# A change to a kernel

A Trainium2 kernel in raw Bass. Each change is traced through the code before it is run; then its result is given, and at the end why.

## The inputs

From the reference program:

~~~python
D_MODEL = 1024
BATCH = 1
SEQ = 512
DEPTH = 2
CTX_LEN = 256
GRID_W = 64
EPS = 1e-6
A_WIDTH = D_MODEL // 4
A_HEADS = 4
A_HEAD_DIM = A_WIDTH // A_HEADS
CHUNK = 128
B_WIDTH = D_MODEL // 2
B_HEADS = 4
B_V_DIM = B_WIDTH // B_HEADS
B_QK_DIM = B_V_DIM // 2
ROPE_AXIS_DIM = B_QK_DIM // 2
ROPE_THETA = 10000.0
Q_BLOCK = 128
C_WIDTH = D_MODEL // 4
C_CONV = 31
MIX_WIDTH = A_WIDTH + B_WIDTH + C_WIDTH
QK_COLS = B_HEADS * 2 * B_QK_DIM
COL_A = 0
COL_Q = COL_A + 2 * A_WIDTH
COL_K = COL_Q + QK_COLS
COL_V = COL_K + QK_COLS
COL_C = COL_V + B_WIDTH
IN_COLS = COL_C + 2 * C_WIDTH
D_FF = ((8 * D_MODEL // 3 + 127) // 128) * 128
FFN_CONV = 3
F32 = jnp.float32
HEAD_DIM = 64
A_HEADS_2 = 8
A_KV_HEADS = 2
A_GROUP = A_HEADS_2 // A_KV_HEADS
B_HEADS_2 = 8
NA_ROWS = 8
NA_COLS = 16
MLA_HEADS = 16
MLA_Q_LORA = 768
MLA_KV_LORA = 256
MLA_NOPE_DIM = 64
MLA_ROPE_DIM = 32
MLA_V_DIM = 64
D_FF_2 = 2816
CONV_WIDTH = 3
N_MOD = 6
DEEPNORM_ALPHA = (2 * DEPTH) ** 0.25
def setup_inputs(seed=0):
    out = dict(first_inputs(seed))
    for name, value in second_inputs(seed + 1).items():
        if name != "x":
            out[name + "_2"] = value
    return out
def setup_inputs(seed=0):
    import zlib
    import numpy as np
    out = dict(_drawn_inputs(seed))
    spreads = {}
    factors = {'ln_v_g': 3.447,
     'ln_v_b': 7.989,
     'b_s': 7.976,
     'q_norm_g': 6.572,
     'k_norm_g': 6.123,
     'subln_g': 2.703,
     'conv_b': 8.0,
     'ln_c_g': 4.355,
     'ln_c_b': 8.0,
     'ffn_conv_b': 5.193,
     'ctx_2': 8.0,
     'c_ctx_2': 4.069,
     'l0_q_gain_2': 8.0,
     'l0_k_gain_2': 8.0,
     'l0_rpb_2': 6.536,
     'l0_ln1_b_2': 2.817,
     'l0_conv_b_2': 8.0,
     'l0_ln2_b_2': 2.819,
     'l1_cq_gain_2': 8.0,
     'l1_ckv_gain_2': 8.0,
     'l1_w_uq_2': 5.805,
     'l1_ln1_b_2': 2.945,
     'l1_conv_b_2': 36.073,
     'l1_ln2_b_2': 2.876}
    for name, (base, spread) in spreads.items():
        noise = np.random.default_rng([zlib.crc32(name.encode()), seed]).standard_normal(out[name].shape)
        drawn = base * np.exp(spread * noise) if base else spread * noise
        out[name] = __import__('jax').numpy.asarray(drawn.astype(out[name].dtype))
    for name, factor in factors.items():
        out[name] = (out[name] * factor).astype(out[name].dtype)
    return out
~~~

## The kernel

This version passes the check below. Parts that the changes do not touch are left out, as marked.

~~~python
import math
from contextlib import ExitStack, contextmanager
import numpy as np
import concourse.bass as bass
from concourse import mybir
ALU = mybir.AluOpType
ACT = mybir.ActivationFunctionType
AX = mybir.AxisListType
F32 = mybir.dt.float32
F32R = mybir.dt.float32r
P = 128
D = 1024
DC = D // P
LAT, CTX = 512, 256
TOK = LAT + CTX
NTC = TOK // P
# ... lines 17 to 20 left out
KMAX = HFF
# ... lines 22 to 26 left out
LOG_EXP, SILU = "natural_log_exp_and_others", "silu_and_others"
# ... lines 28 to 60 left out
    def __init__(self, name, w, kc, cols, toks, k0=0, m=P, regular=False):
        self.name, self.w, self.kc, self.cols, self.toks, self.k0, self.m = name, w, kc, cols, toks, k0, m
        self.regular = regular
        self.n = len(cols)
        self.t0 = None
# ... lines 66 to 68 left out
def build(nc, d, out):
    lin = []
    def add(*a, **k):
        x = Linear(*a, **k)
        x.t0 = sum(y.n for y in lin)
        lin.append(x)
        return x
    layers = []
    for blk in range(2):
        for l in range(2):
            L = {"blk": blk, "l": l, "T": LAT if l else TOK}
# ... lines 80 to 90 stand in the diff
                p = f"l{l}_"
# ... lines 92 to 100 stand in the diff
                    uq, ukv = d["l1_w_uq_2"], d["l1_w_ukv_2"]
                    q_nope = lambda p: add("q_nope", uq, 6, [[(96 * h, 64) for h in (2 * p, 2 * p + 1)]], [LAT])
# ... lines 103 to 126 left out
    with ctx:
# ... lines 128 to 136 left out
        def bank(name):
            return ctx.enter_context(nc.psum_tensor(name, [P, 1024], F32))
        X = place("X", [P, DC, TOK])
        hh0 = at[0]
        HH = place("HH", [P, DC, TOK], F32R)
        HL = place("HL", [P, DC, TOK], F32R)
        big0 = at[0]
        BIG = place("BIG", [P, 22 * TOK])
        big = lambda c: BIG[:, c * TOK:(c + 1) * TOK]
# ... lines 146 to 152 left out
        SPH = [place(f"SPH{i}", [P, KMAX, P], F32R) for i in range(2)]
        SPL = [place(f"SPL{i}", [P, KMAX, P], F32R) for i in range(2)]
# ... lines 155 to 157 left out
        VT = place("VT", [P, NTC, 512])
        TMP = [place(f"TMP{i}", [P, TOK]) for i in range(3)]
        CST = place("CST", [P, CONST_COLS])
        PCOL = place("PCOL", [P, 2, P])
        MODS = [place(f"MOD{i}", [P, 2, 48]) for i in range(2)]
        MUL = place("MUL", [P, 2, 2, DC])
# ... lines 164 to 171 left out
        IDENT, BONES = CST[:, 0:128], CST[:, 128:130]
# ... lines 173 to 202 left out
        HHF = place("HHF", [P, DC, TOK], F32, hh0)
# ... lines 204 to 215 left out
        VV = HHF[:, 0:3, LAT:TOK]
        QRP = [HLF[:, 2 * i:2 * i + 2, LAT:TOK] for i in range(2)]
        VTP = [X[:, 3 * i:3 * i + 3, LAT:TOK] for i in range(2)]
        assert 12 * LAT * 4 + 4 * TOK * 4 + 6 * LAT * 4 + 6 * TOK * 4 <= 22 * TOK * 4
        PS = [bank(f"PS{i}") for i in range(4)]
        LIN = PS[0:2]
        STAT, AUX = PS[2], PS[3]
        biasd = nc.dram_tensor("bias_rows", (64, 120 * 32), F32, kind="Internal").ap()
# ... lines 224 to 226 left out
            hi_ready = sem("hi_ready")
            lo_ready = sem("lo_ready")
            tile_done = sem("tile_done")
            tile_free = sem("tile_free")
# ... lines 231 to 238 left out
            act_step = sem("act_step")
# ... lines 240 to 249 left out
            row_ready = sem("row_ready")
            mod_cols = sem("mod_cols")
# ... lines 252 to 254 left out
            mod_copied = sem("mod_copied")
# ... lines 256 to 263 left out
            rs_free = sem("rs_free")
# ... lines 265 to 282 left out
            turned = sem("turned")
# ... lines 284 to 321 left out
            norm_used = sem("norm_used")
# ... lines 323 to 325 left out
            stat_read = sem("stat_read")
            half_written = sem("half_written")
            half_read = sem("half_read")
# ... lines 329 to 332 left out
            conv_scaled = sem("conv_scaled")
            conv_ready = sem("conv_ready")
            gated = sem("gated")
            mixed_hi = sem("mixed_hi")
# ... lines 337 to 357 left out
            def one(self, sem, at=None):
                if at is None:
                    self.made[sem] = self.made.get(sem, 0) + 1
                    at = self.made[sem]
                self.last = (sem, at)
                return 1
        PARAMS = {}
        for li, L in enumerate(layers):
# ... lines 366 to 392 left out
        def par(li, n, c=0, parts=slice(0, P)):
            part, r = PARAMS[li][0][n]
            return PCOL[parts, part, r + c:r + c + 1]
# ... lines 396 to 414 left out
            return MOD_BLOCKS[half, name, j] if li < 3 else ()
# ... lines 416 to 428 stand in the diff
            return len(STAT_USES) * li + STAT_USES.index(name)
        def half_use(li, name):
            return len(HALF_USES) * li + HALF_USES.index(name)
        def norm_at(li, name):
            return len(NORMS) * li + NORMS.index(name)
# ... lines 434 to 454 left out
        def mod_columns(n0, n1):
            return AUX[:, 256 + n0:256 + n1]
        lead_next = {x.t0 + x.n: y.lead for x, y in zip(lin, lin[1:])}
# ... lines 458 to 469 left out
        def by_columns(x, c):
            if 6 <= c < 10:
                inner = x[:, 0:LAT].rearrange("p (r c) -> p r c", c=GRID_W)[:, :, 8:56]
                return [(slice(0, 384), inner.rearrange("p r (u c) -> p u r c", u=3)),
                        (slice(384, LAT), grid_block(x[:, 0:LAT], 3)), (slice(LAT, TOK), x[:, LAT:TOK])]
            return [(slice(0, LAT), x[:, 0:LAT].rearrange("p (r u c) -> p u r c", u=4, c=16)), (slice(LAT, TOK), x[:, LAT:TOK])]
# ... lines 476 to 486 left out
        def attention_groups(L):
            blk, l = L["blk"], L["l"]
            halves = [slice(0, 64), slice(64, 128)]
            groups = []
            seqs = [(0, LAT, 0, NTC)] + ([(LAT, CTX, LAT // P, CTX // P)] if l == 0 else [])
            def add_group(kind, seq, **k):
# ... lines 493 to 499 stand in the diff
                                  v=[lambda j, h=h: VT[:, j, h * P:(h + 1) * P]], rows=[slice(0, P)], dst=4 + h)
            elif l == 0:
                slots = ["T0", "T1", 5, "H4", "H5", "H6"]
# ... lines 503 to 506 left out
                for p in range(4):
                    for seq in seqs:
                        add_group("plain" if seq[0] else "near", seq if seq[0] else (0, LAT, 0, 4), pair=p,
                                  slots=[0, 1] + ([5 + p, 9 + p] if p else ["H7", "L7"]) + ["T0", "T1", "T2", 5],
                                  maps=[(big(6 + p), big(10 + p), halves[e]) for e in range(2)],
                                  v=[lambda j, c=64 * (2 * p + e): VTB[:, j, c:c + 64] for e in range(2)], rows=halves, dst=4 + p)
            else:
                slots = ["T0", "T1", "T2", "E0", "E1", "E2"]
# ... lines 515 to 518 left out
        before = dict(steps=0, rounds=0, act=0, dve=0, halves=0, pool=0, weighed=0)
        read = [(0, 0), (0, 0)]
        class Attention:
            def __init__(self, L):
                self.diff, self.mla = L["blk"] == 0, L["blk"] == 1 and L["l"] == 1
                self.lag = 3 if self.diff else 2
                self.base = dict(before)
                self.steps = []
# ... lines 527 to 532 stand in the diff
                        if n % 4 > 0 and n // 4 < 7:
                            self.tiles[n] = L["heads"][n // 4 + 1][n % 4 - 1]
                count = dict(rounds=before["rounds"], act=before["act"], dve=before["dve"])
                self.turned, self.copied = {}, {}
# ... lines 537 to 551 left out
                    return r
                def turn_v(p):
# ... lines 554 to 559 stand in the diff
                    if 0 <= m < len(self.steps):
                        G, blocks = self.steps[m]
                        chunks = [(e, j, b) for e in range(len(G["v"])) for j in range(G["nj"]) for b in range(len(blocks))]
                        size = 3 if len(chunks) == 6 else 4
                        parts = [chunks[k:k + size] for k in range(0, len(chunks), size)]
# ... lines 565 to 571 stand in the diff
                        if r["kind"] == "p":
                            for e in range(2):
                                if self.diff or any(f == e for f, _, _ in r["chunks"]):
# ... lines 575 to 582 left out
            def closes(self, n):
                return self.steps[n][1][-1] % 2 == 1
# ... lines 585 to 592 left out
            def slot(self, n, e):
                slots = self.steps[n][0]["slots"]
# ... lines 595 to 636 left out
        for L in layers:
# ... lines 638 to 648 left out
        def shaped(x, like):
            n = len(like.shape)
            if n == 2:
                return x
            if n == 3:
                return x.rearrange("p (r c) -> p r c", c=like.shape[2])
            return x.rearrange("p (r g c) -> p r g c", g=like.shape[2], c=like.shape[3])
# ... lines 656 to 765 left out
            def attention(A):
                if A.mla:
                    for p in range(2):
                        pool.wait_ge(S.hd_ready, 1)
                        rope_pair(p)
                for n, (G, blocks) in enumerate(A.steps):
                    nk = G["nj"] * P
                    for e in range(2):
                        if A.weighed_by_pool(n, e):
                            pool.wait_ge(S.r_pool, A.by_pool[n] - (1 if G["kind"] == "near" and e == 0 else 0))
                            for b in range(len(blocks)):
                                ex = A.slot(n, e)[:, b * nk:(b + 1) * nk]
                                last = pool.tensor_scalar(ex, ex, inverse_col(n, e, b), None, ALU.mult)
                            last.then_inc(S.pool_weighed, 1)
                    if A.mla and n % 4 == 1 and 1 <= n // 4 < 7:
                        p = n // 4 + 1
                        pool.wait_ge(S.hd_ready, p // 2 + 1)
                        pool.wait_ge(S.s_done, A.side(4 * (p - 1), 0))
                        rope_pair(p)
# ... lines 785 to 859 left out
        def _(pe):
# ... lines 861 to 864 left out
            def mm(o, a, b, start, stop):
                return pe.matmul(o, a, b, start=start, stop=stop)
# ... lines 867 to 871 left out
            def keep_clock(n, bank):
                for _ in range(n):
                    mm(bank[:, 0:P], IDENT, IDENT, True, True)
            def tile(t, kc, toks, hi, lo, out=None, mid=None, chunk=None, spare=False):
                slot = t % 2
                pe.wait_ge(S.hi_ready, t + 1)
                if t >= 2 and not spare:
                    pe.wait_ge(S.tile_free, t if out is not None else t - 1)
# ... lines 880 to 888 left out
                pe.wait_ge(S.lo_ready, t + 1)
                for a, n in spans(toks):
# ... lines 891 to 896 stand in the diff
                    pe.wait_ge(S.hi_ready, t + 1)
                    if positive(t - 1):
                        pe.wait_ge(S.tile_free, t - 1)
                    pe.wait_ge(S.lo_ready, t + 1)
# ... lines 901 to 932 left out
            def turn_row(g):
                pe.wait_ge(S.row_ready, g - 7)
                for i in range(2):
                    n = 2 * g + i
                    last = mm(mod_columns(2 * n, 2 * n + 2), MROW[g % 2][:, i * P:(i + 1) * P], PAIRS, True, True)
                return last
# ... lines 939 to 953 left out
            def mixer_job(li, L, job):
# ... lines 955 to 969 left out
                elif kind == "mean":
                    use_stat(li, job)
                    if name == "G":
                        pe.wait_ge(S.tile_free, L["w_in"].t0 + 10)
# ... lines 974 to 985 left out
                elif kind == "turn":
                    use_stat(li, job)
                    if name[0] == "G":
# ... lines 989 to 995 stand in the diff
                    last.then_inc(S.stat_written, 1)
                elif kind == "gate":
                    c = int(name)
                    pe.wait_ge(S.half_read, half_use(li, "w_s") + 1)
# ... lines 1000 to 1005 left out
            def turn_tokens(j0, n, first):
                pe.wait_ge(S.x_landed[j0 > 0], 16 * first)
# ... lines 1008 to 1021 left out
            def norm_parts(toks, center, chunk, full=True, summed=False):
                def statistics(n, grp):
                    e, cols, _ = norm_cols(n, toks, full)
# ... lines 1025 to 1107 left out
            def attention(A, L):
# ... lines 1109 to 1113 left out
                def turn(r):
                    bank_free(r)
                    bank = turn_bank(r)
                    if r["kind"] == "p":
# ... lines 1118 to 1128 left out
                                pe.wait_ge(S.dve_weighed, A.by_dve[m])
                        for k, (e, j, b) in enumerate(r["chunks"]):
# ... lines 1131 to 1140 stand in the diff
                    ring = 2 if A.mla else 3
                    at = G["q0"] + blocks[0] * P
# ... lines 1143 to 1166 left out
                        pe.wait_ge(S.tile_free, max(x.t0 for x in L["heads"][p][:2]) + 1)
# ... lines 1168 to 1180 left out
                def values(r):
# ... lines 1182 to 1198 left out
                    for j in range(G["nj"]):
                        for e, rows in enumerate(G["rows"]):
                            last = mm(turn_bank(r)[rows, 0:256], G["v"][e](G["j0"] + j), PTR[:, NTC * e + j, at:at + 256],
                                      j == 0, j == G["nj"] - 1)
                    last.then_inc(S.t_done, 1)
# ... lines 1204 to 1216 stand in the diff
                        x = A.tiles[n]
                        hi, lo = (CQH, CQL) if x.kc == 6 else (CKH, CKL)
                        tile(x.t0, x.kc, x.toks[0], hi, lo, STAT)
                    if A.mla:
# ... lines 1221 to 1227 stand in the diff
                    if not A.mla:
                        for r in rr[2:]:
# ... lines 1230 to 1234 left out
            def turn_rows(n):
# ... lines 1236 to 1239 left out
                pe.transpose(par_bank(n)[:, 0:rows], PSTG[n % 2][0:rows, :], IDENT[0:rows, 0:rows]).then_inc(S.par_turned, w.one(S.par_turned))
            def lam_sums(o):
                pe.wait_ge(S.lam_in, w.seen(S.lam_in))
                mm(o, ONES[0:64, 0:1].to_broadcast([64, P]), LAM[0:64, 0:2], True, True).then_inc(S.lam_done, w.one(S.lam_done))
            turn_rows(0)
            for li, L in enumerate(layers):
# ... lines 1246 to 1288 left out
                if blk == 0:
                    def also(j):
# ... lines 1291 to 1294 left out
                        for job in END.get(j, ()):
                            mixer_job(li, L, job)
# ... lines 1297 to 1302 stand in the diff
                        for i in VALUES_AT.get(j, ()):
                            pe.wait_ge(S.tile_free, L["w_in"].t0 + i + 1)
# ... lines 1305 to 1309 left out
                        if 0 <= i < 5:
                            if i:
                                pe.wait_ge(S.sum_read, i)
# ... lines 1313 to 1325 stand in the diff
                    head_sums, head_spread = norm_parts(T, False, big)
                    m0 = w.made.get(S.rs_done, 0)
                    def head_norm(n):
# ... lines 1329 to 1331 left out
                            head_sums(m0 + n, (4 + n,))
# ... lines 1333 to 1339 stand in the diff
                else:
# ... lines 1341 to 1401 left out
        def _(act):
# ... lines 1403 to 1409 left out
            def split(t, s, kc):
                slot = s % 2
                act.wait_ge(S.slab_landed[slot], 16 * slabs_of[t])
                if t >= 2:
                    act.wait_ge(S.tile_done, t - 1)
                act.activation(SPH[slot][:, 0:kc, :], RAW[slot][:, 0:kc, :], ACT.Copy).then_inc(S.hi_ready, 1)
            def split_next(t):
                split(t + 1, t + 1, kc_of[t + 1])
# ... lines 1418 to 1518 left out
            def make_h_normed(T, li, k):
                for c in range(DC):
# ... lines 1521 to 1523 left out
                    for n, (a, m) in enumerate(spans(T)):
                        act.wait_ge(*w.last)
                        act.activation(TMP[c % 2][:, a:a + m], X[:, c, a:a + m], ACT.Identity, scale=MUL[:, k, n, c:c + 1],
                                       bias=MODS[li % 2][:, n, 24 * k + c:24 * k + c + 1]).then_inc(S.act_step, w.one(S.act_step))
# ... lines 1528 to 1545 left out
            def mix(c, src, toks):
                act.wait_ge(S.mix_in, w.seen(S.mix_in))
                act.wait_ge(*w.last)
                act.activation(HH[:, c, 0:toks], src[:, 0:toks], ACT.Copy).then_inc(S.mix_hi, w.one(S.mix_hi))
            def read_turns(dsts, n):
                for dst, cnt in dsts:
                    act.wait_ge(S.turned, w.seen(S.turned))
                    ps = (STAT, AUX)[turns[0] % 2]
                    turns[0] += 1
# ... lines 1555 to 1561 stand in the diff
                    if r["kind"] == "p":
                        m = r["step"]
                        at = A.ring_cols(m)
                        size = at.stop - at.start
                        for e, js, k in strips(r):
                            src = bank[:, k * P:k * P + len(js) * size].rearrange("p (j n) -> p j n", n=size)
# ... lines 1568 to 1575 stand in the diff
                            last = act.activation(big(c)[:, A.out_cols(r["step"])], bank[:, 0:256], ACT.Copy)
                        else:
                            for cols, dst in A.out_parts(r["step"], HH, c):
# ... lines 1579 to 1589 left out
                def read_tile(n):
                    x, p = A.tiles[n], n // 4 + 1
                    split_next(x.t0)
                    act.wait_ge(S.tile_done, x.t0 + 1)
# ... lines 1594 to 1605 left out
                for n in range(A.n):
                    early = [r for r in A.rounds[n][:2] if r["act"] and r["kind"] == "p"]
                    late = [r for r in A.rounds[n][2:] if r["act"] and r["kind"] == "p"]
# ... lines 1609 to 1620 left out
                    if A.mla:
                        read_outs(n)
                    for r in late:
# ... lines 1624 to 1629 stand in the diff
                if not A.mla:
                    read_outs(A.n - 1)
# ... lines 1632 to 1638 left out
            for li, L in enumerate(layers):
                blk, l, T = L["blk"], L["l"], L["T"]
                if li == 0:
                    act.wait_ge(S.par_copied, 1)
                    act.wait_ge(*w.last)
                    act.activation(SC[:, :, :].rearrange("p c n -> p n c"), PCOL[:, 1, 0:32].rearrange("p (n c) -> p n c", c=DC), ACT.Silu)\
                        .then_inc(S.act_step, w.one(S.act_step))
# ... lines 1646 to 1684 left out
                if blk == 0:
# ... lines 1686 to 1700 left out
                    def read_stat(job, dst):
                        act.wait_ge(S.stat_written, stat_use(li, job) + 1)
                        nj = NTC if job[5] == "V" else T // P
                        act.activation(dst, STAT[:, 0:nj * P].rearrange("p (j n) -> p j n", n=P), ACT.Copy).then_inc(S.stat_read, 1)
                    def turned_g(c):
                        return big(2 + c)[:, 0:T].rearrange("p (j n) -> p j n", n=P)
                    def turned_v(c):
                        return VT[:, :, c * P:(c + 1) * P]
                    def gated_hi(c):
                        act.wait_ge(S.gated, 2 * li + c + 1)
                        act.activation(HH[:, c, 0:T], big(c)[:, 0:T], ACT.Copy).then_inc(S.mixed_hi, 1)
                    def early(j):
# ... lines 1713 to 1716 left out
                        if j in (13, 14):
                            read_stat(f"turn G{j - 13}", turned_g(j - 13))
                        if j == 18:
# ... lines 1720 to 1735 stand in the diff
                        act.wait_ge(*w.last)
                        ps = LIN[s % 2][:, 0:toks]
                        if 4 <= c < 12:
                            name = f"{'K' if c >= 8 else 'Q'}{c % 4}"
                            square_of(name, [LIN[s % 2]])
                            act.activation(big(c)[:, 0:toks], ps, ACT.Identity, scale=par(li, "kg" if c >= 8 else "qg"))\
                                .then_inc(S.tile_free, w.one(S.tile_free, t + 1))
                        else:
                            act.activation(big(c)[:, 0:toks], ps, ACT.Gelu_apprx_tanh if c < 4 else ACT.Copy)\
                                .then_inc(S.tile_free, w.one(S.tile_free, t + 1))
# ... lines 1746 to 1754 left out
                        if j == 12:
                            for n in range(2):
                                act.wait_ge(S.gmlp_scaled, 2 * li + n + 1)
                                act.activation(big(2 + n)[:, 0:T], big(2 + n)[:, 0:T], ACT.Identity, bias=par(li, "vb", n)).then_inc(S.gmlp_ready, 1)
# ... lines 1759 to 1774 stand in the diff
                        mix(2 + c, big(4 + c), T)
                elif l == 0:
                    def evac(j, t, s):
                        c = L["order"][j]
                        act.wait_ge(S.tile_done, t + 1)
                        act.wait_ge(*w.last)
                        if c < 6:
                            act.activation(big(c), LIN[s % 2][:, 0:TOK], ACT.Copy).then_inc(S.tile_free, w.one(S.tile_free, t + 1))
                        else:
# ... lines 1784 to 1786 left out
                            last.then_inc(S.tile_free, w.one(S.tile_free, t + 1))
                        i = j + 1 - QK_AT
                        if 0 <= i < 5:
                            if i >= 2:
                                act.wait_ge(S.norm_used, norms_end + i - 1)
# ... lines 1792 to 1933 left out
        def _(dve):
# ... lines 1935 to 1949 left out
            def split(t, slot, kc):
                dve.wait_ge(S.hi_ready, t + 1)
                dve.tensor_tensor(SPL[slot][:, 0:kc, :], RAW[slot][:, 0:kc, :], SPH[slot][:, 0:kc, :].bitcast(F32),
                                  ALU.subtract).then_inc(S.lo_ready, 1)
# ... lines 1954 to 1966 left out
                def add(k):
                    dve.wait_ge(S.sq_part, w.seen(S.sq_part, 2 if k == 1 else 1))
                    dve.wait_ge(*w.last)
                    dve.tensor_tensor(TMP[2][:, 0:toks], TMP[2][:, 0:toks], TMP[k % 2][:, 0:toks], ALU.add)\
                        .then_inc(S.sq_added, w.one(S.sq_added))
# ... lines 1972 to 2062 left out
            def fold_norm(li, k, g, b):
                for n in range(conds_of(li, 24 * k)):
                    scale, shift = MUL[:, k, n, :], MODS[li % 2][:, n, 24 * k:24 * k + 8]
# ... lines 2066 to 2071 left out
            def make_h(toks, normed, which, A, B, before=None):
# ... lines 2073 to 2085 left out
                for c in range(DC):
# ... lines 2087 to 2089 left out
                    src = X[:, c, 0:toks]
# ... lines 2091 to 2108 left out
            def rope(x, mask, cos, sin, tmp):
                dve.wait_ge(*w.last)
                dve.stream_shuffle(tmp[:, 0:LAT], x, mask).then_inc(S.dve_step, w.one(S.dve_step))
                dve.wait_ge(*w.last)
                dve.tensor_tensor(tmp[:, 0:LAT], tmp[:, 0:LAT], sin, ALU.mult).then_inc(S.dve_step, w.one(S.dve_step))
# ... lines 2114 to 2120 stand in the diff
                    if r["kind"] == "p":
                        at = A.ring_cols(r["step"])
                        size = at.stop - at.start
                        for e, js, k in strips(r):
                            src = bank[:, k * P:k * P + len(js) * size].rearrange("p (j n) -> p j n", n=size)
# ... lines 2126 to 2132 left out
                def maxima(n, late=()):
                    G, blocks = A.steps[n]
                    u = blocks[0]
                    if G["kind"] == "near" and u == 0:
                        dve.wait_ge(S.bias_landed[G["pair"] % 2], 512 * (G["pair"] // 2 + 1))
# ... lines 2138 to 2191 left out
                def read_outs(n):
                    for r in A.rounds[n]:
# ... lines 2194 to 2199 stand in the diff
                    if A.mla:
                        for r in early:
# ... lines 2202 to 2221 left out
                    if n + 1 < len(A.steps):
                        maxima(n + 1, late)
                        late = ()
                    if n < len(A.steps):
                        invert(n, 0)
                    if A.diff and 1 <= n <= len(A.steps):
# ... lines 2228 to 2233 stand in the diff
            def residual(x, which, T, summed=False, squared=False, then=None):
# ... lines 2235 to 2237 left out
                def evac(j, t, s):
                    dve.wait_ge(S.tile_done, t + 1)
# ... lines 2240 to 2302 left out
            def modulation(li, raw, m0, m1, which, done):
                part, r = PARAMS[li][0]["b"]
                MOD = MODS[li % 2]
                for n in range(2):
                    k = (m1 if conds_of(li, m1) > n else 16) - m0
                    dve.wait_ge(*w.last)
                    dve.tensor_tensor(MOD[:, n, m0:m0 + k], raw.rearrange("p (m v) -> p v m", v=2)[:, n, 0:k], PCOL[:, part, r + m0:r + m0 + k], ALU.add)\
                        .then_inc(S.dve_step, w.one(S.dve_step))
                dve.wait_ge(*w.last)
                for k in which:
                    for n in range(conds_of(li, 24 * k)):
                        sc = MOD[:, n, 24 * k + 8:24 * k + 16]
                        step = done if k == which[-1] and n == conds_of(li, 24 * k) - 1 else S.dve_step
                        dve.wait_ge(*w.last)
                        if li < 2:
                            pt, r = PARAMS[li][0][("g1", "g2")[k]]
                            dve.scalar_tensor_tensor(out=MUL[:, k, n, :], in0=sc, scalar=1.0, in1=PCOL[:, pt, r:r + 8], op0=ALU.add, op1=ALU.mult)\
                                .then_inc(step, w.one(step))
                        else:
                            dve.tensor_scalar(MUL[:, k, n, :], sc, 1.0, None, ALU.add).then_inc(step, w.one(step))
                dve.wait_ge(*w.last)
            for li, L in enumerate(layers):
# ... lines 2325 to 2351 left out
                if blk == 0:
# ... lines 2353 to 2394 left out
                        dve.wait_ge(S.tile_free, L["w_in"].t0 + L["order"].index(c) + 1)
# ... lines 2396 to 2403 left out
                    def scale(name, gain, done):
                        inverse_made(name)
                        for n, c in enumerate(norm_chunks(name)):
                            dve.scalar_tensor_tensor(out=big(c)[:, 0:T], in0=big(c)[:, 0:T], scalar=par(li, gain, n), in1=inverse_place(li, name)[:, 0:T], op0=ALU.mult, op1=ALU.mult)\
                                .then_inc(done, w.one(done))
                        dve.wait_ge(*w.last)
                        dve.memset(SM[:, 13:14], 0.0).then_inc(S.norm_used, w.one(S.norm_used))
                    def gate(c):
                        nj = T // P
# ... lines 2413 to 2419 left out
                    def mixed_lo(c, src):
                        dve.wait_ge(S.mixed_hi, 4 * li + (0, 1, 6, 7).index(c) + 1)
                        dve.wait_ge(*w.last)
                        dve.tensor_tensor(HL[:, c, 0:T], src[:, 0:T], HH[:, c, 0:T].bitcast(F32), ALU.subtract)\
                            .then_inc(S.mix_ready, w.one(S.mix_ready))
                    def finish(j):
# ... lines 2426 to 2443 left out
                        if j == 9:
                            dve.wait_ge(S.half_written, half_use(li, "w_s") + 1)
                            dve.wait_ge(*w.last)
                            dve.tensor_copy(WST[:, :, :], AUX[:, 512:512 + 4 * P].rearrange("p (h n) -> p h n", h=4)).then_inc(S.half_read, w.one(S.half_read))
                        if j == 10:
# ... lines 2449 to 2463 stand in the diff
                        c = grp[0]
                        dve.wait_ge(*w.last)
                        dve.scalar_tensor_tensor(out=big(c)[:, 0:T], in0=big(c)[:, 0:T], scalar=par(li, "sub"), in1=RS[:, 0:T], op0=ALU.mult, op1=ALU.mult)\
# ... lines 2467 to 2470 left out
                elif l == 0:
                    def gain(i):
# ... lines 2473 to 2475 left out
                        dve.scalar_tensor_tensor(out=big(c)[:, 0:TOK], in0=big(c)[:, 0:TOK], scalar=par(li, "kg" if c == 4 else "qg"), in1=TMP[i % 2][:, :], op0=ALU.mult, op1=ALU.mult)\
                            .then_inc(S.norm_used, w.one(S.norm_used))
# ... lines 2478 to 2517 left out
                            dve.wait_ge(S.tile_free, L["w_in"].t0 + 3)
# ... lines 2519 to 2656 left out
~~~

## The check

Each version is built for the chip and then run in the instruction-level simulator with its race detector on. The run must end, and the outputs must be finite and agree with the reference within bounds. A version can fail by a data race, a semaphore race, a deadlock, NaN or inf, wrong values, a read of memory that it has not written, or a refusal by the build. The simulator fills memory that was never written with NaN and refuses most reads of bytes that still belong to an earlier tile. The race detector takes semaphore waits and drains, with what follows from them, as order. Queue order serves between TensorE's matmuls and transposes, except in the row-tile case below; on another engine it does not order a compute instruction's write after an earlier compute instruction's read, whatever the distance. It also counts as data races, when nothing orders them, two engines on one PSUM bank and 32-partition quadrant, reads included; two matmuls from different row tiles of one tiling mode into one bank and quadrant; and two Pool instructions in which different Q7 cores both read or both write the same 16 partitions, the cores being counted from each operand's start partition. A wait on an engine's compute instruction covers its earlier compute instructions. Most reads of SBUF or PSUM bytes last written under another tensor's name are refused, padding included.

## Change 1, to the kernel above

~~~diff
--- before.py
+++ after.py
@@ -80,11 +80,12 @@
             T = L["T"]
             if blk == 0:
                 src = {n: d[n][l] for n in ("w_mod", "w_in", "w_out", "w_gate", "w_val", "w_down")}
-                order = [16, 17, 18, 19, 8, 9, 10, 11, 2, 3, 0, 1, 4, 5, 6, 7, 12, 13, 14, 15]
+                order = [16, 17, 18, 19, 8, 9, 10, 11, 2, 3, 0, 1, 4, 5, 6, 7, 12, 13, 14]
                 wide = set(range(8, 16))
                 L["order"] = order
                 L["w_in"] = add("w_in", src["w_in"], DC, [m * P for m in order],
                                 [TOK if m in wide else T for m in order])
+                L["late"], L["late_chunk"] = add("late", src["w_in"], DC, [15 * P], [TOK]), 15
                 gate, val = (src["w_gate"], 0), (src["w_val"], 0)
                 down, wout, L["w_ada"] = src["w_down"], src["w_out"], src["w_mod"]
             else:
@@ -92,9 +93,10 @@
                 gate, val = (d[p + "w_up_2"], 0), (d[p + "w_up_2"], FFC * P)
                 down, wout, L["w_ada"] = d[p + "w_down_2"], d[p + "w_out_2"], d[p + "w_ada_2"]
                 if l == 0:
-                    order = [5, 14, 15, 16, 17, 4, 0, 1, 2, 3, 10, 11, 12, 13, 6, 7, 8, 9]
+                    order = [5, 14, 15, 16, 17, 4, 0, 1, 2, 3, 10, 11, 12, 13, 6, 7, 8]
                     L["order"] = order
-                    L["w_in"] = add("w_in", d["l0_w_in_2"], DC, [m * P for m in order], [TOK] * 18)
+                    L["w_in"] = add("w_in", d["l0_w_in_2"], DC, [m * P for m in order], [TOK] * 17)
+                    L["late"], L["late_chunk"] = add("late", d["l0_w_in_2"], DC, [9 * P], [TOK]), 9
                 else:
                     L["w_in"] = add("w_in", d["l1_w_in_2"], DC, [6 * P, 7 * P, [(1024, 32)] * 4] + [m * P for m in range(6)],
                                     [TOK] * 3 + [LAT] * 6)
@@ -416,13 +418,13 @@
         def conds_of(li, m):
             return 1 if li % 2 and m >= 16 else 2
         STAT_USES = ["sum K0", "sum K1", "sum K2", "sum K3", "mean G", "sum G", "turn G0", "sum Q0", "turn G1", "sum Q1", "gate 0",
-                     "sum Q2", "gate 1", "sum Q3", "mean C", "sum C", "turn V0", "turn V1", "turn V2", "turn V3"]
+                     "sum Q2", "gate 1", "sum Q3", "mean C", "sum C", "turn V0"]
         HALF_USES = ["w_s"]
         NORMS = ["K0", "K1", "K2", "K3", "G", "Q0", "Q1", "Q2", "Q3", "C"]
         SQUARES = ["K0", "K1", "K2", "K3", "G", "G", "Q0", "Q1", "Q2", "Q3", "C", "C"]
         MID = {5: ["sum K0"], 6: ["sum K1"], 7: ["sum K2"], 8: ["sum K3"], 9: ["w_s"], 10: ["mean G"], 11: ["sum G"],
-               13: ["turn G0"], 14: ["turn G1"], 15: ["gate 0"], 16: ["gate 1"], 17: ["mean C"], 18: ["sum C"], 19: ["turn V1"]}
-        END = {13: ["sum Q0"], 14: ["sum Q1"], 15: ["sum Q2"], 16: ["sum Q3"], 18: ["turn V0"], 19: ["turn V2"]}
+               13: ["turn G0"], 14: ["turn G1"], 15: ["gate 0"], 16: ["gate 1"], 17: ["mean C"], 18: ["sum C"]}
+        END = {13: ["sum Q0"], 14: ["sum Q1"], 15: ["sum Q2"], 16: ["sum Q3"], 18: ["turn V0"]}
         TAPS_AT = [{4: 7, 5: 5, 6: 5, 7: 5, 8: 5, 9: 5, 10: 5, 11: 6, 12: 5, 13: 4, 14: 4, 15: 3, 16: 3},
                    {4: 8, 5: 6, 6: 6, 7: 5, 8: 3, 9: 3, 10: 5, 11: 5, 12: 4, 13: 4, 14: 4, 15: 4, 16: 5}]
         def stat_use(li, name):
@@ -493,7 +495,7 @@
                 q0, nq, j0, nj = seq
                 groups.append(dict(q0=q0, nq=nq, j0=j0, nj=nj, kind=kind, **k))
             if blk == 0:
-                slots = ["T0", "T1"] + [12, 13, 14, 15, 2, 3]
+                slots = [18, 19, 20, 21, "T0", "T1", 2, 3]
                 for h in range(4):
                     for seq in seqs:
                         add_group("diff", seq, slots=slots, maps=[(big(4 + h), big(8 + h), r) for r in halves],
@@ -527,6 +529,10 @@
                 for G in attention_groups(L):
                     self.steps += [(G, [u]) for u in range(NTC - 2)] if G["nq"] == LAT else [(G, [0, 1])]
                 self.n = len(self.steps) + self.lag + 1
+                self.late = L.get("late")
+                self.pieces = {} if self.mla else {0: (0, 1), 1: (2, 3)} if self.diff else {0: (0, 1, 2, 3)}
+                self.evac_at = max(self.pieces, default=None)
+                self.mix_at = {2: 0, 3: 1, 4: 6, 5: 7} if self.diff else {}
                 self.tiles = {}
                 if self.mla:
                     for n in range(len(self.steps)):
@@ -554,6 +560,7 @@
                     return [new("v", True, False, pair=p, j0=j0, nj=nj) for j0, nj in ((0, 4), (4, 2))]
                 self.first = turn_v(0) if self.mla else []
                 self.rounds = []
+                turned = 1
                 for n in range(self.n):
                     m, c = n - self.lag, n - self.lag - 1
                     rr = []
@@ -565,7 +572,11 @@
                         for k, part in enumerate(parts):
                             on_dve = not self.diff and (k == (1 if self.mla else 0) or k == 2 and m % 2 == 0)
                             rr.append(("p", not on_dve, on_dve, dict(step=m, chunks=part)))
-                    if 0 <= c < len(self.steps) and self.closes(c):
+                    out = 0 <= c < len(self.steps) and self.closes(c)
+                    if self.diff and n > self.lag and not out and turned < 4:
+                        rr += [("v", True, False, dict(pair=turned, j0=j0, nj=nj)) for j0, nj in ((0, 4), (4, 2))]
+                        turned += 1
+                    if out:
                         rr.insert(2 if self.mla else len(rr), ("o", True, not self.diff, dict(step=c)))
                     rr = [new(kind, a, d, **k) for kind, a, d, k in rr]
                     for r in rr:
@@ -891,6 +902,22 @@
                     for k in range(kc):
                         last = mm(out[:, a:a + n], SPL[slot][:, k, :], hi[:, k, a:a + n], False, k == kc - 1)
                 last.then_inc(S.tile_done, 1)
+            def piece(t, i):
+                slot = t % 2
+                if i == 0:
+                    pe.wait_ge(S.hi_ready, t + 1)
+                if i == 2:
+                    pe.wait_ge(S.lo_ready, t + 1)
+                for a, n, high, ks in (((0, LAT, True, range(0, 5)),), ((0, LAT, True, range(5, 8)), (LAT, CTX, True, range(0, 4))),
+                                       ((LAT, CTX, True, range(4, 8)), (LAT, CTX, False, range(8))), ((0, LAT, False, range(8)),))[i]:
+                    for k in ks:
+                        if high:
+                            mm(AUX[:, a:a + n], SPH[slot][:, k, :], HH[:, k, a:a + n], k == 0, False)
+                            mm(AUX[:, a:a + n], SPH[slot][:, k, :], HL[:, k, a:a + n], False, False)
+                        else:
+                            last = mm(AUX[:, a:a + n], SPL[slot][:, k, :], HH[:, k, a:a + n], False, k == DC - 1)
+                if i == 3:
+                    last.then_inc(S.tile_done, 1)
             def lead(x, hi, lo, ready, order, between=None):
                 pair = [(x.t0 + s, (x.t0 + s) % 2) for s in range(2)]
                 for t, slot in pair:
@@ -989,7 +1016,7 @@
                         c, nj = 2 + int(name[1]), T // P
                         pe.wait_ge(S.gmlp_ready, 2 * li + int(name[1]) + 1)
                     else:
-                        c, nj = 12 + int(name[1]), NTC
+                        c, nj = 12, NTC
                         pe.wait_ge(S.tile_free, L["w_in"].t0 + L["order"].index(c) + 1)
                     for j in range(nj):
                         last = pe.transpose(STAT[:, j * P:(j + 1) * P], big(c)[:, j * P:(j + 1) * P], IDENT)
@@ -1131,10 +1158,11 @@
                             at = b * nk + j * P
                             last = pe.transpose(bank[:, k * P:(k + 1) * P], A.slot(m, e)[:, at:at + P], IDENT)
                     else:
-                        pe.wait_ge(S.tile_free, L["heads"][r["pair"]][2].t0 + 1)
+                        pe.wait_ge(S.tile_free, (L["heads"][r["pair"]][2] if A.mla else A.late).t0 + 1)
                         for k in range(r["nj"]):
                             j = r["j0"] + k
-                            last = pe.transpose(bank[:, k * P:(k + 1) * P], VV[:, j // 2, P * (j % 2):P * (j % 2) + P], IDENT)
+                            v = VV[:, j // 2, P * (j % 2):P * (j % 2) + P] if A.mla else big(12 + r["pair"])[:, j * P:(j + 1) * P]
+                            last = pe.transpose(bank[:, k * P:(k + 1) * P], v, IDENT)
                     last.then_inc(S.t_done, 1)
                 def scores(n, part):
                     G, blocks = A.steps[n]
@@ -1204,13 +1232,22 @@
                 def step(r):
                     (values if r["kind"] == "o" else turn)(r)
                 rs_read()
-                keep_clock(8 if A.mla else 10 if A.diff else 3, STAT if A.mla else AUX)
+                if A.mla:
+                    keep_clock(8, STAT)
                 for r in A.first:
                     turn(r)
                 for part in range(2):
                     scores(0, part)
                 for n in range(A.n):
                     rr = A.rounds[n]
+                    if n == 0 and A.diff:
+                        pe.wait_ge(S.mod_copied, 1)
+                        pe.wait_ge(S.half_read, half_use(li, "w_s") + 1)
+                        pe.wait_ge(S.stat_read, stat_use(li, "turn V0") + 1)
+                    for i in A.pieces.get(n, ()):
+                        piece(A.late.t0, i)
+                    if n and n - 1 == A.evac_at:
+                        pe.wait_ge(S.tile_free, A.late.t0 + 1)
                     for r in rr[:2]:
                         step(r)
                     if n in A.tiles:
@@ -1221,7 +1258,7 @@
                         for r in rr[2:]:
                             step(r)
                     if n < 3:
-                        keep_clock(((13, 0, 0) if A.mla else (9, 7, 7) if A.diff else (8, 8, 0))[n], STAT if A.mla else AUX)
+                        keep_clock(((13, 0, 0) if A.mla else (0, 0, 7) if A.diff else (0, 8, 0))[n], STAT if A.mla else AUX)
                     if n + 1 < len(A.steps):
                         for part in range(2):
                             scores(n + 1, part)
@@ -1297,6 +1334,8 @@
                     def mid(j):
                         for job in MID.get(j, ()):
                             mixer_job(li, L, job)
+                        if li == 0 and j == 18:
+                            turn_row(23).then_inc(S.mod_cols, w.one(S.mod_cols))
                     linear(L["w_in"], HH, HL, also, S.h_ready, mid=mid)
                 elif l == 0:
                     def qk_chunks(j):
@@ -1313,13 +1352,7 @@
                             pe.wait_ge(S.squares, squares_end + i + 1)
                             pair_sums(TMP[i % 2], TOK).then_inc(S.sum_written, 1)
                     linear(L["w_in"], HH, HL, None, S.h_ready, mid=qk_chunks)
-                if li == 0:
-                    turn_row(23).then_inc(S.mod_cols, w.one(S.mod_cols))
                 if blk == 0:
-                    mixer_job(li, L, "turn V3")
-                    pe.wait_ge(S.mod_copied, 1)
-                    pe.wait_ge(S.stat_read, stat_use(li, "turn V3") + 1)
-                    pe.wait_ge(S.half_read, half_use(li, "w_s") + 1)
                     pe.wait_ge(S.norm_used, norm_at(li, "Q3") + 1)
                     attention(L["attention"], L)
                     rs_read()
@@ -1333,7 +1366,7 @@
                         if n == 4:
                             keep_clock(8, AUX)
                 elif l == 0:
-                    pe.wait_ge(S.tile_free, L["w_in"].t0 + 18)
+                    pe.wait_ge(S.tile_free, L["w_in"].t0 + L["w_in"].n)
                     pe.wait_ge(S.qk_ready, w.seen(S.qk_ready))
                     pe.wait_ge(S.swap_landed, 32)
                     attention(L["attention"], L)
@@ -1555,7 +1588,7 @@
                     act.wait_ge(*w.last)
                     act.activation(dst, ps[:, 0:cnt * n].rearrange("p (j n) -> p j n", n=n), ACT.Copy)\
                         .then_inc(S.turn_free, w.one(S.turn_free))
-            def attention(A, L):
+            def attention(A, L, begin=None, mixed=None):
                 def read_turn(r):
                     act.wait_ge(S.t_done, r["n"] + 1)
                     bank = turn_bank(r)
@@ -1568,8 +1601,11 @@
                             last = act.activation(PTR[:, NTC * e + js[0]:NTC * e + js[-1] + 1, at], src, ACT.Copy)
                     elif r["kind"] == "v":
                         p, j0, nj = r["pair"], r["j0"], r["nj"]
-                        last = act.activation(VTP[p % 2][:, j0 // 2:(j0 + nj) // 2, :],
-                                              bank[:, 0:nj * P].rearrange("p (a n) -> p a n", n=256), ACT.Copy)
+                        if A.diff:
+                            last = act.activation(VT[:, j0:j0 + nj, p * P:(p + 1) * P], bank[:, 0:nj * P].rearrange("p (j n) -> p j n", n=P), ACT.Copy)
+                        else:
+                            last = act.activation(VTP[p % 2][:, j0 // 2:(j0 + nj) // 2, :],
+                                                  bank[:, 0:nj * P].rearrange("p (a n) -> p a n", n=256), ACT.Copy)
                     else:
                         c = A.steps[r["step"]][0]["dst"]
                         if A.diff:
@@ -1624,6 +1660,19 @@
                         read_turn(r)
                     if n in A.tiles:
                         read_tile(n)
+                    if n == 0 and begin:
+                        begin()
+                    if n == 0 and A.late:
+                        split_next(A.late.t0)
+                    if n == A.evac_at:
+                        act.wait_ge(S.tile_done, A.late.t0 + 1)
+                        c = L["late_chunk"]
+                        for cols, src in by_columns(AUX[:, 0:TOK], c) if not A.diff else [(slice(0, TOK), AUX[:, 0:TOK])]:
+                            last = act.activation(shaped(big(c)[:, cols], src), src, ACT.Copy)
+                        last.then_inc(S.tile_free, 1)
+                        split_next(A.late.t0 + 1)
+                    if n in A.mix_at:
+                        mixed(A.mix_at[n])
                     for r in A.rounds[n]:
                         if r["kind"] == "v":
                             read_turn(r)
@@ -1720,16 +1769,19 @@
                             act.wait_ge(S.conv_centered, li + 1)
                             square_of("C", [big(16), big(17)])
                             inverse("C")
-                        if j == 19:
-                            act.wait_ge(S.norm_used, norm_at(li, "Q3") + 1)
-                            read_stat("turn V0", turned_v(0))
-                            act.preload_act_table_set(SILU)
-                            for n in range(2):
-                                act.wait_ge(S.conv_scaled, 2 * li + n + 1)
-                                act.activation(big(16 + n)[:, 0:T], big(16 + n)[:, 0:T], ACT.Silu, bias=par(li, "cbb", n))\
-                                    .then_inc(S.act_step, w.one(S.act_step))
-                            act.preload_act_table_set(LOG_EXP)
-                            read_stat("turn V1", turned_v(1))
+                    def conv_silu():
+                        act.preload_act_table_set(SILU)
+                        for n in range(2):
+                            act.wait_ge(S.conv_scaled, 2 * li + n + 1)
+                            act.activation(big(16 + n)[:, 0:T], big(16 + n)[:, 0:T], ACT.Silu, bias=par(li, "cbb", n))\
+                                .then_inc(S.act_step, w.one(S.act_step))
+                        act.preload_act_table_set(LOG_EXP)
+                    def mixed(c):
+                        if c < 2:
+                            gated_hi(c)
+                            return
+                        act.wait_ge(S.act_step, w.made[S.act_step])
+                        act.activation(HH[:, c, 0:T], big(10 + c)[:, 0:T], ACT.Copy).then_inc(S.mixed_hi, 1)
                     def evac(j, t, s):
                         c, toks = L["order"][j], L["w_in"].toks[j]
                         act.wait_ge(S.tile_done, t + 1)
@@ -1759,16 +1811,11 @@
                             act.preload_act_table_set(LOG_EXP)
                         if 13 <= j < 17:
                             inverse(f"Q{j - 13}")
-                        if j == 19:
-                            read_stat("turn V2", turned_v(2))
+                        if j == 18:
+                            act.wait_ge(S.norm_used, norm_at(li, "Q3") + 1)
+                            read_stat("turn V0", turned_v(0))
                     linear(L["w_in"], evac, early)
-                    gated_hi(0)
-                    read_stat("turn V3", turned_v(3))
-                    gated_hi(1)
-                    act.wait_ge(*w.last)
-                    act.activation(HH[:, 6, 0:T], big(16)[:, 0:T], ACT.Copy).then_inc(S.mixed_hi, 1)
-                    act.activation(HH[:, 7, 0:T], big(17)[:, 0:T], ACT.Copy).then_inc(S.mixed_hi, 1)
-                    attention(L["attention"], L)
+                    attention(L["attention"], L, conv_silu, mixed)
                     act.wait_ge(S.sub_in, w.seen(S.sub_in))
                     norm([(c,) for c in range(4, 8)], T, big, P)
                     for c in range(4):
@@ -2114,7 +2161,7 @@
                 dve.tensor_tensor(x, x, cos, ALU.mult).then_inc(S.dve_step, w.one(S.dve_step))
                 dve.wait_ge(*w.last)
                 dve.tensor_tensor(x, x, tmp[:, 0:LAT], ALU.add).then_inc(S.dve_step, w.one(S.dve_step))
-            def attention(A, L):
+            def attention(A, L, begin=None, mixed=None):
                 def read_turn(r):
                     dve.wait_ge(S.t_done, r["n"] + 1)
                     bank = turn_bank(r)
@@ -2194,6 +2241,8 @@
                         if r["kind"] == "o" and r["dve"]:
                             read_turn(r)
                 maxima(0)
+                if begin:
+                    begin()
                 for n in range(A.n):
                     early = [r for r in A.rounds[n][:2] if r["dve"] and r["kind"] == "p"]
                     late = [r for r in A.rounds[n][2:] if r["dve"] and r["kind"] == "p"]
@@ -2228,6 +2277,12 @@
                         subtract_maps(n - 1)
                     for r in late:
                         read_turn(r)
+                    if n == 0 and A.late:
+                        split(A.late.t0 + 1, (A.late.t0 + 1) % 2, DC)
+                    if n == A.evac_at:
+                        split(A.late.t0 + 2, A.late.t0 % 2, DC)
+                    if n in A.mix_at:
+                        mixed(A.mix_at[n])
                 if not A.mla:
                     read_outs(A.n - 1)
                 w.last = (S.pt_dve, A.end["dve"])
@@ -2449,15 +2504,11 @@
                             center("G", S.gmlp_centered)
                         if j == 17:
                             center("C", S.conv_centered)
-                        if j == 18:
-                            scale("C", "cg", S.conv_scaled)
+                        if j == 18 and li == 0:
+                            dve.wait_ge(S.mod_cols, 1)
+                            modulation(0, mod_columns(32, 96), 16, 48, (1,), S.mod_copied)
                     linear(L["w_in"], lambda j, t, s: finish(j))
-                    if li == 0:
-                        dve.wait_ge(S.mod_cols, 1)
-                        modulation(0, mod_columns(32, 96), 16, 48, (1,), S.mod_copied)
-                    for c in (0, 1, 6, 7):
-                        mixed_lo(c, big(c if c < 2 else 10 + c))
-                    attention(L["attention"], L)
+                    attention(L["attention"], L, lambda: scale("C", "cg", S.conv_scaled), lambda c: mixed_lo(c, big(c if c < 2 else 10 + c)))
                     dve.wait_ge(*w.last)
                     dve.memset(SM[:, 9:10], 0.0).then_inc(S.sub_in, w.one(S.sub_in))
                     def sub(grp, RS):
~~~

### Trace

1. Hunks in order.
 - (a) Block 0 `w_in` drops chunk 15 (19 tiles), which becomes the one-tile Linear `late`. Block 1, l=0 drops chunk 9 (17 tiles) in the same way.
 - (b) `STAT_USES`, `MID` and `END` lose turn V1 to V3.
 - (c) The diff slots become `[18, 19, 20, 21, "T0", "T1", 2, 3]`.
 - (d) `pieces`, `evac_at`, `mix_at` and "v" rounds are added.
 - (e) PE gains `piece`, writing AUX[:, 0:768] from SPH/SPL, HH and HL.
 - (f) "turn V" is fixed to chunk 12; `turn` reads `big(12 + pair)`.
 - (g) In PE attention, the keep_clock before step 0 goes except for mla, three waits move into n == 0, and a `tile_free` wait is added at `evac_at + 1`.
 - (h) `turn_row(23)` moves into mid(18); the block before attention goes.
 - (i) ACT gains the VT write, `begin`, splits, evacuation and `mixed`.
 - (j) DVE gains `begin`, two splits and `mixed_lo`; modulation moves to j == 18.

2. Do the pieces accumulate correctly? AUX[:, 0:512] is bank 0 and 512:768 is bank 1.
 - Piece 0 runs k=0..4 with start at k == 0.
 - Piece 1 runs k=5..7, then bank 1 with k=0..3 and its own start.
 - Piece 2 runs bank 1 with k=4..7, then its low part.
 - Piece 3 runs the low part of bank 0, and its last matmul increments `tile_done`.
 - Each bank has one start, and all eight k appear in the high and the low part. The scores between pieces 1 and 2 do not disturb the sums if they use other banks. The arithmetic closes.

3. Is AUX free at the first piece?
 - In block 0, n == 0 waits `mod_copied`, `half_read` and the "turn V0" `stat_read` before `piece(A.late.t0, i)`. The old code put AUX matmuls (`keep_clock(10, AUX)`) after `mod_copied`, `half_read` and a later `stat_read`; the AUX readers named here are covered by the first two.
 - In block 1 the old `keep_clock(3, AUX)` wrote AUX at that point after the retained `tile_free`, `qk_ready` and `swap_landed` waits.
 - The later AUX user is held by `pe.wait_ge(S.tile_free, A.late.t0 + 1)`, at n=2 in block 0 and n=1 in block 1. It precedes `keep_clock(7, AUX)` at n=2 and `keep_clock(8, AUX)` at n=1.

4. Can the late tile deadlock?
 - ACT at n=0 runs `conv_silu`, which waits `conv_scaled`. DVE makes it right after `maxima(0)`, which needs only scores(0), issued before any piece.
 - ACT then splits late.t0+1; its `tile_done` threshold is late.t0, already reached by `w_in`.
 - At n=1 it waits `tile_done` late.t0+1, from pieces 2 and 3, which precede PE's wait on `tile_free` at n=2. It then splits late.t0+2, whose threshold is the count just reached.
 - DVE's splits wait for the matching `hi_ready`, so SPL is also reused after that tile. No cycle appears. Whether the following Linear expects two tiles already split depends on unprinted `linear` and `lead` code.

5. Do the V turns come in time? With l=0 each head has five steps and `closes` holds for c=1, 3, 4, 6, and so on.
 - The "v" rounds fall at n=4 (pair 1), n=6 (pair 2) and n=9 (pair 3); head 1's first output is at n=10.
 - With l=1 they fall at n=4, 6 and 8, and head 1 is needed at n=9.
 - VT columns p*128 match `VT[:, j, h * P:(h + 1) * P]`. Chunks 12 to 15 are no longer exp slots, so the sources survive.

6. Do HH and HL survive until the late matmuls end? In block 0 the first `mixed(0)` is at n=2, after ACT waited for the late `tile_done` at n=1. DVE writes HL after `mixed_hi`, in order 0, 1, 6, 7, matching its count. In block 1 the H4 slot belongs to step 1, whose scores PE issues after all four pieces; the Trainium skill says matmuls complete in program order. This closes.

7. Do the moved slots collide? T0/T1 now serve step 2, after ACT has waited `conv_scaled` at n=0. Slots 2 and 3 serve step 3; the gate inputs were consumed by j=16. For 18 to 21 the conv code is not printed, so nothing more can be said.

8. What went with the removed block before block 0's attention? The old `mixer_job(li, L, "turn V3")` executed `pe.wait_ge(S.tile_free, L["w_in"].t0 + L["order"].index(c) + 1)` with index(15) = 19, hence a count of t0+20. It therefore proved that both LIN tensors had been evacuated. Block 1 keeps such a wait explicitly: `L["w_in"].t0 + L["w_in"].n`.

9. What does PE now know before `scores(0, part)`?
 - "turn V0" waits index(12) = 16, a count of t0+17. Chunk 13 is j=17 and chunk 14 is j=18, so neither is covered by that wait.
 - For j=17, "sum C" in mid(18) presumably waits on ACT's squares made in early(18), after evac 17.
 - For j=18 the candidate is `pe.wait_ge(S.norm_used, norm_at(li, "Q3") + 1)`. ACT makes `inverse("Q3")` at j=16, so DVE can finish that scale before ACT evacuates j=18.
 - The "turn V0" `stat_read`, which ACT makes after evac 18, would cover it, but PE waits for it only inside n == 0, after both parts of scores(0).

10. Do scores(0) use that bank? `ring = 2 if A.mla else 3`, AUX serving the late tile and the turns, and the `stat_read` wait placed just before scores(1) all fit a ring PS[0], PS[1], STAT. Then step 0 writes PS[0] and PS[1], which are `LIN`. In layer 0, j=18 has even t if t0 is 0, hence LIN[0]. ACT reads `LIN[s % 2]` into big(14) while PE may write scores there. The Trainium skill's PSUM page says two engines on one bank and quadrant at once is a collision, and the check counts it. The body of `scores` is partly left out, so a wait there cannot be excluded.

11. Can mid(18) break the modulation? `turn_row(23)` still precedes DVE's wait of 1 on `mod_cols`, and AUX stays held until `mod_copied`. Earlier row turns are not printed.

12. Weighing: counts, accumulation and deadlock order close on the printed lines. The open place is the lost `tile_free` order between evacuating chunk 14 and the first scores. It would be met in the first layer and is expected as an unordered PSUM access by TensorE and ScalarE. The unprinted part of `scores` leaves real uncertainty.

Verdict before the run: it fails with a data race (chance of passing: 44 in 100).

### Result

The version failed with a data race.

~~~text
PsumBankConflict: PSUM bank conflict (core 0): Activation READ(PS0) and the earlier PE WRITE(PS0) both use PSUM bank 0, partitions 0-31, and nothing orders them: the earlier instruction is PE instruction #1306 and engine Activation is only synchronized with PE instructions through #1299.
Prior Instruction I-3479 :  PE Matmult wait:S[rs_free]>=1 out=[dt.float32@PS0_set:[[1024, 128], [1, 512]]] in=[dt.float32@BIG_52_set+6144:[[16896, 64], [1, 512]], dt.float32@BIG_52_set+3072:[[16896, 64], [1, 128]]] start_tensor_calc=True stop_tensor_calc=True tile_size=(64, 128) tile_position=(0, 0) 
Current Instruction I-22221 : ACT Activation wait:S[row_ready]>=16 out=[dt.float32@BIG_52_set+10752:[[16896, 128], [1, 768]]] in=[dt.float32@PS0_set:[[1024, 128], [1, 768]], 0, 1, 0] func=ActivationFunctionType.Copy  update:S[tile_free]++1
~~~

## Trying a fix

Steps 8 to 10 found this. The ACT read of PS0 writes BIG at 10752 = 14 * 768, chunk 14's evacuation; PE #1306, a 64-row matmul into PS0, is a score. PE needs `tile_free` of all nineteen tiles before `attention`, since scores(0) precedes n == 0.

~~~diff
--- before.py
+++ after.py
@@ -1354,4 +1354,5 @@
                     linear(L["w_in"], HH, HL, None, S.h_ready, mid=qk_chunks)
                 if blk == 0:
+                    pe.wait_ge(S.tile_free, L["w_in"].t0 + L["w_in"].n)
                     pe.wait_ge(S.norm_used, norm_at(li, "Q3") + 1)
                     attention(L["attention"], L)
~~~

The count t0 + 19 is reached by ACT's evacuation of chunk 14, which needs only work that PE has already issued, so no deadlock should follow and both LIN tensors are free before the first score. The late tile adds its own increment afterwards. The remaining risk is a second race that this one hid: slots 18 to 21 against the conv or inverse data, whose code is left out. Chance of passing: 70 in 100.

The patched version failed with a data race.

~~~text
RaceCondition: Single-core race (core 0)
READ(RAW1_60) without proper synchronization with prior op WRITE(RAW1_60) that updates slab_landed1 to 1584, but this READ only waited on slab_landed1 >= 1568. The prior op is SDMA packets on HWDGE queue of SP (qSPDynamicHW) engines 0,1,2,3,4,5,6,7,8,9,10,11,12,13,14,15 (#485 on engine 0).
Prior Instruction I-949 :  SP DMACopy wait:S[lo_ready]>=196 out=[dt.float32@RAW1_60_set:[[1408, 128], [128, 8], [1, 128]]] in=[dt.float32@in_l0_w_out_2_set+384:[[1024, 128], [131072, 8], [1, 128]]] queue=qSPDynamicHW mode=Copy oob_is_err=True cce_op=AluOpType.bypass single_packet=False ant_dge_precooked=True  update:S[slab_landed1]+=16
[cut]
~~~

### A second try, on top of the first

The first fault is gone: the run now passes block 0 and stops in block 1, l=0, at a race it hid. SP's load into RAW1 waits `lo_ready` 196 and brings `l0_w_out_2` columns from 384, its fourth tile. With 88 tiles in each block 0 layer, 17 in `w_in` and one late, `w_out` starts at 194, so that load is tile 197. The READ, whose engine is cut off, waited only for 1568 = 16 * 98, tile 195's slab, so it likely splits 195 again. `attention` already splits `late.t0 + 2` = 195 on ACT and DVE, and the next Linear likely splits it again, having no `lead` here. Block 0 needs both early splits; block 1 must keep only 194. Both engines' second split therefore has to be confined to `A.diff`, so that the counts agree.

~~~diff
--- before.py
+++ after.py
@@ -1672,5 +1672,6 @@
                             last = act.activation(shaped(big(c)[:, cols], src), src, ACT.Copy)
                         last.then_inc(S.tile_free, 1)
-                        split_next(A.late.t0 + 1)
+                        if A.diff:
+                            split_next(A.late.t0 + 1)
                     if n in A.mix_at:
                         mixed(A.mix_at[n])
@@ -2282,5 +2283,6 @@
                         split(A.late.t0 + 1, (A.late.t0 + 1) % 2, DC)
                     if n == A.evac_at:
-                        split(A.late.t0 + 2, A.late.t0 % 2, DC)
+                        if A.diff:
+                            split(A.late.t0 + 2, A.late.t0 % 2, DC)
                     if n in A.mix_at:
                         mixed(A.mix_at[n])
~~~

Tile 195 is then split once per engine, by the following Linear, and `hi_ready` and `lo_ready` match the tile numbers again, so tile 197 cannot be loaded under a later read of 195. The risk is that block 1's `w_out` does lead with two tiles and would then wait forever; the race in RAW1 speaks against it. A third fault in later code is also possible. Chance of passing: 77 in 100.

The patched version passed the check.

The passing run bears out the added wait and the split counts, but it does not show the left-out `linear` and `lead` code: that the next Linear splits tile 195 itself was a guess there. The 88 tiles of a block 0 layer also rest on left-out lines; the counts 196 and 1584 in the message agree with them. No chip ran the patched version. The patch cures both faults. The added wait holds the first scores until chunk 14 is evacuated, and block 1 gives up the change's early split of `late.t0 + 2`, an overlap with `attention`. The late tile and its pieces stay.

## Why change 1 failed

Two rules decide, one for each fault.

The first is the check's bank rule: two engines on one PSUM bank and 32-partition quadrant need an order, reads included. Before the change the "turn V3" `tile_free` wait supplied it ahead of the first scores. The Trainium skill's PSUM page says that the chip raises an error when such a pair is on the bank and quadrant at once, mostly with wrong data for the read, and early scores could also overwrite chunk 14 before it is copied. A chip is exposed to harm (not run).

The second is that a DMA may refill a buffer only after its last read. SP takes the `lo_ready` count as proof that a slab has been read for the last time, which holds while each engine splits each tile once. A repeated split reads the slab after that count has released it. Before the change `attention` outside mla made no such splits, so in block 1, l=0, the Linears alone kept the counts. On a chip the second read could meet the weights of tile 197, the next in that slot (not run).

The trace in hindsight. The forecast was right. Steps 8 to 10 decided it: the lost t0+20, the remaining t0+17, the late `stat_read`, and LIN[0] as the bank.

Step 10's ring was inferred from `ring = 2 if A.mla else 3`, because the body of `scores` is partly left out; the result settles that no hidden wait there covers the read. Step 9's j=17 cover by "sum C" rests on a guess, and the added wait makes it unnecessary.

Step 4's doubt over tiles already split was the place of the second fault, which the first one hid. The runs bear it out for block 1, where the patched version passes with one tile of the following Linear split early; block 0 keeps two. The code that makes the difference stays unprinted. Step 12 was wrong to list the counts as closed and to name a single open place: it dropped step 4's doubt, and in block 1, l=0, the split counts did not close.

To carry over. When a job is removed from the end of a matmul stream, recount which tile each remaining wait covers, and check that the next matmul into the same PSUM bank and quadrant is ordered after the evacuation of the last tile there. When work for a following stream is done early, check in each block how much of it that stream still does itself.
